# A change to a kernel

A Trainium2 kernel in Tile for eight cores. Each change is traced through the code before it is run; then its result is given, and at the end why.

## The inputs

From the reference program:

~~~python
D_MODEL = 1024
BATCH = 1
SEQ = 1024
DEPTH = 1
HEAD_DIM = 64
NSA_HEADS = 8
NSA_KV_HEADS = 2
NSA_GROUP = NSA_HEADS // NSA_KV_HEADS
CMP_BLOCK = 32
CMP_STRIDE = 16
CMP_HIDDEN = 256
SLC_BLOCK = 64
N_SELECT = 16
WINDOW = 512
NSA_Q_BLOCK = 64
N_BRANCH = 3
CONV_CHANNELS = 256
CONV_WIDTH = 31
GLA_HEADS = 4
GLA_KEY_DIM = 128
GLA_VALUE_DIM = 256
GLA_GATE_RANK = 16
GLA_TAU = 16.0
GLA_CHUNK = 64
REL_BUCKETS = 32
REL_MAX_DIST = 128
D_FF = -(-8 * D_MODEL // (3 * 256)) * 256
PLE_DIM = 256
EPS = 1e-6
NEG = -1e30
BIG = 1e30
D_MIX = NSA_HEADS * HEAD_DIM + CONV_CHANNELS + GLA_VALUE_DIM
IN_SPLITS = (
    NSA_HEADS * HEAD_DIM,
    NSA_KV_HEADS * HEAD_DIM, NSA_KV_HEADS * HEAD_DIM,
    NSA_KV_HEADS * HEAD_DIM, NSA_KV_HEADS * HEAD_DIM,
    NSA_KV_HEADS * HEAD_DIM, NSA_KV_HEADS * HEAD_DIM,
    NSA_HEADS * N_BRANCH,
    2 * CONV_CHANNELS,
    GLA_KEY_DIM, GLA_KEY_DIM, GLA_VALUE_DIM,
    GLA_GATE_RANK,
    GLA_VALUE_DIM,
)
D_IN = sum(IN_SPLITS)
~~~

The reference program's inputs, by name, type and shape, before any split over the cores:

~~~text
x: bfloat16 [1, 1024, 1024]
p: bfloat16 [1, 1, 1024, 256]
rel_bias: bfloat16 [32, 8]
mix_norm_g: bfloat16 [1, 1024]
w_in: bfloat16 [1, 1024, 2600]
w_out: bfloat16 [1, 1024, 1024]
cmp_pos_k: bfloat16 [1, 32, 64]
cmp_w1_k: bfloat16 [1, 2048, 256]
cmp_b1_k: bfloat16 [1, 256]
cmp_w2_k: bfloat16 [1, 256, 64]
cmp_pos_v: bfloat16 [1, 32, 64]
cmp_w1_v: bfloat16 [1, 2048, 256]
cmp_b1_v: bfloat16 [1, 256]
cmp_w2_v: bfloat16 [1, 256, 64]
conv_w: bfloat16 [1, 31, 256]
conv_b: bfloat16 [1, 256]
conv_ln_g: bfloat16 [1, 256]
conv_ln_b: bfloat16 [1, 256]
gla_w_alpha: bfloat16 [1, 16, 128]
gla_b_alpha: bfloat16 [1, 128]
gla_norm_g: bfloat16 [1, 256]
ffn_norm_g: bfloat16 [1, 1024]
ffn_w_gate: bfloat16 [1, 1024, 2816]
ffn_w_up: bfloat16 [1, 1024, 2816]
ffn_w_down: bfloat16 [1, 2816, 1024]
ple_norm_g: bfloat16 [1, 1024]
ple_w_gate: bfloat16 [1, 1024, 1024]
ple_w_proj: bfloat16 [1, 256, 1024]
final_norm_g: bfloat16 [1024]
~~~

## The kernel

This version passes the check below.

~~~python
import math
import numpy as np
import ml_dtypes
import concourse.bass as bass
import concourse.tile as tile
from concourse import mybir
BF = mybir.dt.bfloat16
F32 = mybir.dt.float32
ACT = mybir.ActivationFunctionType
OP = mybir.AluOpType
AX = mybir.AxisListType
ALL8 = ("core_a", "core_b", "hbm")
GROUPS = [list(range(8))]
EPS = 1e-6
NEG = -1e30
from contextlib import ExitStack
NW = 10
NL = 5
def input_shard_spec():
    return {
        "x": (None, ALL8, None),
        "p": (None, None, ALL8, None),
        "rel_bias": (None, ALL8),
        "cmp_w1_k": (None, None, ALL8),
        "cmp_w1_v": (None, None, ALL8),
        "cmp_b1_k": (None, ALL8),
        "cmp_b1_v": (None, ALL8),
    }
def _bucket(d):
    n = np.maximum(d, 0)
    nf = np.maximum(n, 1).astype(np.float32)
    large = 16 + (np.log(nf / np.float32(16)) / np.float32(math.log(8.0)) * np.float32(16)).astype(np.int32)
    return np.where(n < 16, n, np.minimum(large, 31))
def _consts():
    bf = ml_dtypes.bfloat16
    i = np.arange(128)
    ident = (i[:, None] == i[None, :]).astype(np.float32)
    j128 = (i[:, None] + i[None, :] == 127).astype(np.float32)
    j63 = (i[:, None] + i[None, :] == 62).astype(np.float32)
    wk = np.where(i[None, :] >= i[:, None], NEG, 0.0)
    wq = np.where(i[:, None] >= i[None, :], NEG, 0.0)
    same = (i[:, None] // 64) == (i[None, :] // 64)
    tri = (same & (i[:, None] <= i[None, :])).astype(np.float32)
    cb = np.concatenate([ident, j128, j63, wk, wq, tri], axis=1).astype(bf)
    lo = (same & (i[:, None] > i[None, :])).astype(np.float32)
    cf = np.concatenate([tri / 16.0, lo / 16.0], axis=1).astype(np.float32)
    d = np.arange(2048) - 1023
    b = _bucket(d)
    oh = np.zeros((33, 2048), np.float32)
    oh[b, np.arange(2048)] += 1.0
    oh[31, :] -= 1.0
    oh[:, d < 0] = 0.0
    oh[32, d < 0] = NEG
    ind = np.zeros((3, 2, 1024), np.float32)
    ind[0, 0] = 1.0
    ind[1, 1] = 1.0
    ind[2, 0, 0:63] = 1.0
    return cb, cf, oh.astype(bf), ind.astype(bf)
def kernel(tc, ins, outs):
    nc = tc.nc
    V, S, P, T, Y = nc.vector, nc.scalar, nc.gpsimd, nc.tensor, nc.sync
    cb_np, cf_np, oh_np, ind_np = _consts()
    cb_d = nc.inline_tensor(cb_np, name="c_bf")
    cf_d = nc.inline_tensor(cf_np, name="c_f32")
    oh_d = nc.inline_tensor(oh_np, name="c_oh")
    ind_d = nc.inline_tensor(ind_np, name="c_ind")
    w3 = ins["w_in"][0].rearrange("(k p) c -> p k c", p=128)
    out = outs[0]
    vtab = nc.dram_tensor("vtab", [2048], BF)
    es = ExitStack()
    es.enter_context(tc.manual_schedule())
    main = es.enter_context(tc.tile_pool(name="main", bufs=1))
    wk = es.enter_context(tc.tile_pool(name="wk", bufs=2))
    wts = es.enter_context(tc.tile_pool(name="wts", bufs=1))
    psn = [tc.tile_pool(name="psA", bufs=8, space=bass.MemoryType.PSUM)]
    psp = [psn[0].__enter__()]
    def next_psum(name, last=False):
        psn[0].__exit__(None, None, None)
        psn[0] = tc.tile_pool(name=name, bufs=8, space=bass.MemoryType.PSUM, reuse_waits="tile")
        psp[0] = es.enter_context(psn[0]) if last else psn[0].__enter__()
    at_cm = tc.tile_pool(name="attn", bufs=1)
    at_ = at_cm.__enter__()
    def bank(dt=F32, n=512, name=None, tag="bk"):
        return psp[0].tile([128, n], dt, tag=tag, bufs=2 if tag == "p2" else 1, name=name or "pst")
    def sbank(dt=F32, n=512, name=None):
        return psp[0].tile([128, n], dt, tag="b", bufs=8, name=name or "pst")
    def big(name):
        return psp[0].tile([128, 1024], F32, tag="bb", bufs=2, name=name)
    def mm(o, l, r, st, sp, skip=False):
        T.matmul(o, l, r, start=st, stop=sp, skip_group_check=skip)
    def wload(src, shape, name):
        t = wts.tile(shape, BF, tag="w", bufs=NW, name=name)
        Y.dma_start(out=t[:], in_=src)
        return t
    def colsrc(nm, c0, n):
        return ins[nm][0].rearrange("(k p) c -> p k c", p=128)[:, :, c0:c0 + n]
    zw = main.tile([128, 512], BF, name="zw")
    V.memset(zw[:], 0.0)
    def warm(n):
        pw = sbank(name="pw")
        for _ in range(n):
            mm(pw[:], zw[:, 0:128], zw[:], True, True, True)
    xown = main.tile([128, 1024], BF, name="xown")
    Y.dma_start(out=xown[:], in_=ins["x"][0])
    vecA = main.tile([128, 128], BF, name="vecA")
    V.memset(vecA[:], 0.0)
    S.dma_start(out=vecA[0:8, :], in_=ins["mix_norm_g"][0].rearrange("(a b) -> a b", b=128))
    cb = main.tile([128, 768], BF, name="cb")
    Y.dma_start(out=cb[:], in_=cb_d[:, :])
    ident, J128, J63 = cb[:, 0:128], cb[:, 128:256], cb[:, 256:384]
    WK, WQ, TRI = cb[:, 384:512], cb[:, 512:640], cb[:, 640:768]
    ident = cb[:, 0:128]
    def bcast(eng, nm, n, src):
        t = main.tile([128, n], BF, name="bc_" + nm)
        eng.dma_start(out=t[:], in_=src.to_broadcast([128, n]))
        return t
    sqk = wts.tile([64, 8, 3, 128], BF, tag="w", bufs=NW, name="sqk")
    C0 = wload(w3[:, :, 512:896], [128, 8, 384], "C0")
    C1 = wload(w3[:, :, 896:1304], [128, 8, 408], "C1")
    C2 = wload(w3[:, :, 0:512], [128, 8, 512], "C2")
    wga = main.tile([128, 8, 16], BF, name="wga")
    S.dma_start(out=wga[:], in_=w3[:, :, 2328:2344])
    vecs = main.tile([128, 128], BF, name="vecs")
    V.memset(vecs[:], 0.0)
    rel = main.tile([33, 1], BF, name="rel")
    V.memset(rel[:], 1.0)
    P.dma_start(out=rel[0:32, :], in_=ins["rel_bias"][:, :])
    oh = wk.tile([33, 2048], BF, tag="xf", bufs=3, name="oh")
    P.dma_start(out=oh[:], in_=oh_d[:, :])
    P.dma_start(out=vecs[64:126, :], in_=ins["conv_w"][0].rearrange("l (h c) -> (l h) c", h=2))
    scr = nc.dram_tensor("scr", [8, 64], BF)
    gates_n = [0]
    def gate_on(ap):
        Y.dma_start(out=scr[gates_n[0]:gates_n[0] + 1, 0:ap.shape[-1]], in_=ap)
        gates_n[0] += 1
    mhalf = main.tile([128, 8], F32, name="mhalf")
    V.memset(mhalf[:], -0.5)
    pidp = P.partition_id()
    def rstd_of(sumsq, n, scale, w=1):
        t = wk.tile([128, w], F32, tag="rs%d" % w, bufs=4, name="rs")
        V.tensor_scalar(t[:], sumsq, scale, EPS, OP.mult, OP.add)
        r = wk.tile([128, w], F32, tag="rr%d" % w, bufs=4, name="rr")
        P.tensor_tensor(r[:], t[:], mhalf[:, 0:w], OP.pow)
        return r
    KV = at_.tile([128, 2, 8, 128], BF, name="KV")
    QK = at_.tile([128, 3, 8, 128], BF, name="QK")
    Vsw = at_.tile([128, 8, 134], BF, name="Vsw")
    HR = at_.tile([64, 8, 64], BF, name="HR")
    GA = at_.tile([128, 8, 65], F32, name="GA")
    HH = at_.tile([128, 9, 2, 32], BF, name="HH")
    RN = main.tile([128, 8, 64], BF, name="RN")
    Z = at_.tile([128, 8, 128], BF, name="Z")
    Zc = at_.tile([128, 3, 128], BF, name="Zc")
    Vc = at_.tile([128, 65], BF, name="Vc")
    gvz = at_.tile([128, 2, 256], BF, name="gvz")
    qtz = at_.tile([128, 4, 128], BF, name="qtz")
    Sz = at_.tile([128, 2, 256], BF, name="Sz")
    kca = at_.tile([128, 128], BF, name="kca")
    V.memset(HH[:, 0, :, :], 0.0)
    col_cm = tc.collective(
        replica_groups=GROUPS, sems=7,
        shared_outs=[KV[:], QK[0:64], Vsw[:], HR[:], GA[:], HH[:, 1:9], RN[:]])
    col = col_cm.__enter__()
    sems = list(col.sems)
    def xch(k, o, i, acquire, **kw):
        inc = col.remote_dma_broadcast_einops(o, i, remote_sem=sems[k], **kw)
        col.wait_inc(sems[k], inc, acquire=[acquire])
    hn = wk.tile([128, 1024], BF, tag="hn", bufs=2, name="hn")
    junk = wk.tile([128, 1024], BF, tag="junk", bufs=1, name="junk")
    ss = wk.tile([128, 1], F32, tag="ss", bufs=4, name="ss")
    S.activation(junk[:], xown[:], ACT.Square, accum_out=ss[:])
    r0 = rstd_of(ss[:], 1, 1.0 / 1024)
    V.tensor_scalar(hn[:], xown[:], r0[:], None, OP.mult)
    P.dma_start(out=vecs[32:64, 0:64], in_=ins["cmp_pos_k"][0])
    P.dma_start(out=vecs[32:64, 64:128], in_=ins["cmp_pos_v"][0])
    P.dma_start(out=vecs[0:1, 0:32], in_=ins["cmp_b1_k"][0:1, :])
    P.dma_start(out=vecs[0:1, 32:64], in_=ins["cmp_b1_v"][0:1, :])
    P.dma_start(out=vecs[8:16, :], in_=ins["ffn_norm_g"][0].rearrange("(a b) -> a b", b=128))
    P.dma_start(out=vecs[16:24, :], in_=ins["ple_norm_g"][0].rearrange("(a b) -> a b", b=128))
    WB = at_.tile([128, 32, 64], BF, name="WB")
    V.memset(WB[0:64, :, 32:64], 0.0)
    V.memset(WB[64:128, :, 0:32], 0.0)
    P.dma_start(out=WB[0:64, :, 0:32], in_=ins["cmp_w1_k"][0].rearrange("(l d) h -> d l h", d=64))
    P.dma_start(out=WB[64:128, :, 32:64], in_=ins["cmp_w1_v"][0].rearrange("(l d) h -> d l h", d=64))
    def transp(h, gcols, name):
        pa_ = sbank(BF, n=1024, name="pta_" + name)
        pb_ = sbank(BF, n=1024, name="ptb_" + name)
        for k in range(8):
            o = pa_[:, k * 128:(k + 1) * 128] if k < 5 else pb_[:, (k - 5) * 128:(k - 4) * 128]
            T.transpose(o, h[:, k * 128:(k + 1) * 128], ident)
        o = wk.tile([128, 8, 128], BF, tag="hT", bufs=2, name=name)
        V.tensor_tensor(o[:, 0:5, :], pa_[:, 0:640].rearrange("p (a b) -> p a b", a=5),
                        gcols[:, 0:5].unsqueeze(2).to_broadcast([128, 5, 128]), OP.mult)
        for k in range(5, 8):
            S.activation(o[:, k, :], pb_[:, (k - 5) * 128:(k - 4) * 128], ACT.Copy, scale=gcols[:, k:k + 1])
        return o
    warm(13)
    pt = sbank(BF, name="pt_vecA")
    T.transpose(pt[:, 0:128], vecA[:], ident)
    colA = main.tile([128, 8], F32, name="colA")
    V.tensor_copy(colA[:], pt[:, 0:8])
    xT = transp(hn, colA[:], "xT")
    warm(2)
    zb = zw[64:128, :].unsqueeze(1)
    for b in range(3):
        S.activation(QK[64:128, b, :, :].rearrange("p a b -> p (a b)").rearrange("p (a b) -> p a b", a=2),
                     zb.to_broadcast([64, 2, 512]), ACT.Copy)
    V.tensor_copy(kca[:], zw[:, 0:128])
    V.memset(kca[96:97, 0:63], 1.0)
    V.tensor_copy(Zc[:].rearrange("p a b -> p (a b)"), zw[:, 0:384])
    C3 = wts.tile([128, 8, 512], BF, tag="w", bufs=NW, name="C3")
    C4 = wts.tile([128, 8, 272], BF, tag="w", bufs=NW, name="C4")
    C5 = wts.tile([128, 8, 512], BF, tag="w", bufs=NW, name="C5")
    DG = [wts.tile([128, 31, 128], BF, tag="w", bufs=NW, name="DG%d" % c) for c in range(2)]
    cols = main.tile([128, 128], F32, name="cols")
    posT = main.tile([128, 32], BF, name="posT")
    def build_dg(a, b, eng):
        for t in range(a, b):
            c = cols[:, 64 + (t % 31) * 2 + t // 31:65 + (t % 31) * 2 + t // 31]
            if eng is S:
                S.activation(DG[t // 31][:, t % 31, :], ident, ACT.Copy, scale=c)
            else:
                eng.tensor_scalar(DG[t // 31][:, t % 31, :], ident, c, None, OP.mult)
    skv = at_.tile([128, 2, 128], BF, name="skv")
    sv = at_.tile([128, 8, 134], BF, name="sv")
    def proj(o, w, c0):
        for k in range(8):
            mm(o, w[:, k, c0:c0 + o.shape[0]], xT[:, k, :], k == 0, k == 7)
    pk = [sbank(name="pkv%d" % t) for t in range(2)]
    for t in range(2):
        proj(pk[t][:, 0:128], C0, t * 128)
    V.tensor_copy(skv[0:64, 0, :], pk[0][0:64, 0:128])
    S.copy(skv[64:128, 0, :], pk[1][0:64, 0:128])
    V.tensor_copy(skv[0:64, 1, :], pk[0][64:128, 0:128])
    S.copy(skv[64:128, 1, :], pk[1][64:128, 0:128])
    xch(0, KV[:], skv[:], KV[:], repeat="R p g t -> S p g R t")
    vrow = wk.tile([1, 2048], BF, tag="xf", bufs=3, name="vrow")
    for c in range(4):
        pv = sbank(name="pv")
        mm(pv[0:1, :], rel[:], oh[:, c * 512:c * 512 + 512], True, True)
        if c % 2 == 0:
            S.copy(vrow[:, c * 512:(c + 1) * 512], pv[0:1, :])
        else:
            V.tensor_copy(vrow[:, c * 512:(c + 1) * 512], pv[0:1, :])
    S.dma_start(out=vtab[:].rearrange("(a b) -> a b", a=1), in_=vrow[:])
    HT = at_.tile([128, 256], BF, name="HT")
    HC = at_.tile([128, 1024], BF, name="HC")
    vt = vtab[:]
    V.tensor_copy(HC[:].rearrange("p (a b) -> p a b", a=2), zw[:].unsqueeze(1).to_broadcast([128, 2, 512]))
    Y.dma_start(out=HT[:], in_=bass.AP(tensor=vt.tensor, offset=896, ap=[[1, 128], [1, 256]]))
    Y.dma_start(out=HC[0:63, :], in_=bass.AP(tensor=vt.tensor, offset=0, ap=[[16, 63], [1, 1024]]))
    cf = main.tile([128, 256], F32, name="cf")
    P.dma_start(out=cf[:], in_=cf_d[:, :])
    walpha = main.tile([16, 128], BF, name="walpha")
    P.dma_start(out=walpha[:], in_=ins["gla_w_alpha"][0])
    balpha = bcast(P, "balpha", 128, ins["gla_b_alpha"][0:1, :])
    pt = sbank(BF, name="pt_vec")
    T.transpose(pt[:, 0:128], vecs[:], ident)
    V.tensor_copy(cols[:], pt[:, 0:128])
    V.tensor_copy(posT[:], cols[:, 32:64])
    V.tensor_scalar(cols[:, 64:126], cols[:, 64:126], 0.5, None, OP.mult)
    pks, pkw = sbank(name="pks"), sbank(name="pkw")
    proj(pks[:, 0:128], C0, 256)
    proj(pkw[:, 0:128], C1, 128)
    V.memset(sv[:, :, 64:65], 1.0)
    V.memset(sv[:, :, 129:130], 1.0)
    V.memset(sv[:, :, 133:134], 0.0)
    for g in range(2):
        V.tensor_copy(sqk[:, g * 4:g * 4 + 4, 1, :], pks[g * 64:g * 64 + 64, 0:128].unsqueeze(1).to_broadcast([64, 4, 128]))
        S.copy(sqk[:, g * 4:g * 4 + 4, 2, :], pkw[g * 64:g * 64 + 64, 0:128].unsqueeze(1).to_broadcast([64, 4, 128]))
    pvs, pvw = sbank(name="pvs"), sbank(name="pvw")
    for k in range(8):
        mm(pvs[:, 0:128], xT[:, k, :], C1[:, k, 0:128], k == 0, k == 7)
    for k in range(8):
        mm(pvw[:, 0:152], xT[:, k, :], C1[:, k, 256:408], k == 0, k == 7)
    pga = sbank(name="pga")
    gaT = main.tile([16, 128], BF, name="gaT")
    proj(pga[0:16, 0:128], wga, 0)
    eg = wk.tile([128, 24], F32, tag="eg", name="eg")
    S.activation(eg[:], pvw[:, 128:152], ACT.Tanh, scale=0.5)
    for g in range(2):
        V.tensor_copy(sv[:, g * 4:g * 4 + 4, 0:64], pvs[:, g * 64:g * 64 + 64].unsqueeze(1).to_broadcast([128, 4, 64]))
        S.copy(sv[:, g * 4:g * 4 + 4, 65:129], pvw[:, g * 64:g * 64 + 64].unsqueeze(1).to_broadcast([128, 4, 64]))
    V.tensor_copy(gaT[:], pga[0:16, 0:128])
    V.tensor_scalar(sv[:, :, 130:133], eg[:].rearrange("p (a b) -> p a b", a=8), 0.5, 0.5, OP.mult, OP.add)
    pla = sbank(name="pla")
    mm(pla[:, 0:128], gaT[:], walpha[:], True, True)
    xa = at_.tile([128, 128], F32, name="xa")
    ab = at_.tile([128, 128], F32, name="ab")
    la = at_.tile([128, 128], F32, name="la")
    V.tensor_tensor(xa[:], pla[:, 0:128], balpha[:], OP.add)
    V.scalar_tensor_tensor(ab[:], xa[:], -1.0, xa[:], OP.mult, OP.min)
    build_dg(0, 10, V)
    pq = [sbank(name="pq%d" % t) for t in range(2)]
    for b in range(4):
        proj(pq[b // 2][:, (b % 2) * 128:(b % 2) * 128 + 128], C2, b * 128)
    for t in range(2):
        p3 = pq[t][:, 0:256].rearrange("p (a b) -> p a b", a=2)
        for o in range(2):
            dst, src = sqk[:, 4 * t + o:4 * t + o + 3:2, 0, :], p3[o * 64:o * 64 + 64]
            if t == 0:
                V.tensor_scalar(dst, src, 0.125, None, OP.mult)
            else:
                S.activation(dst, src, ACT.Copy, scale=0.125)
    xch(1, QK[0:64], sqk[:], QK[0:64], rearrange="R p S b t -> S p b R t")
    xch(2, Vsw[:], sv[:], Vsw[:], rearrange="R p S f -> S p R f")
    S.activation(ab[:], ab[:], ACT.Exp)
    S.activation(ab[:], ab[:], ACT.Ln, bias=1.0)
    V.scalar_tensor_tensor(la[:], xa[:], 0.0, ab[:], OP.min, OP.subtract)
    V.memset(QK[64:65, 1, :, :], 1.0)
    V.memset(QK[64:66, 2, :, :], 1.0)
    V.tensor_copy(QK[64:65, 2, :, :].rearrange("p a b -> p (a b)").rearrange("p (a b) -> p a b", a=2),
                  zw[64:65, :].unsqueeze(1).to_broadcast([1, 2, 512]))
    V.tensor_copy(Z[:].rearrange("p a b -> p (a b)").rearrange("p (a b) -> p a b", a=2), zw[:].unsqueeze(1).to_broadcast([128, 2, 512]))
    V.memset(Vc[:], 0.0)
    V.memset(Vc[0:63, 64:65], 1.0)
    W2 = at_.tile([64, 8, 2, 64], BF, name="W2")
    V.memset(W2[0:32, :, 1, :], 0.0)
    V.memset(W2[32:64, :, 0, :], 0.0)
    P.dma_start(out=W2[0:32, :, 0, :], in_=ins["cmp_w2_k"][0].rearrange("(r j) d -> j r d", j=32))
    P.dma_start(out=W2[32:64, :, 1, :], in_=ins["cmp_w2_v"][0].rearrange("(r j) d -> j r d", j=32))
    gate_on(sqk[0:1, 7, 0, 0:64])
    Y.dma_start(out=C3[:], in_=w3[:, :, 1816:2328])
    Y.dma_start(out=C4[:], in_=w3[:, :, 2328:2600])
    wo = [None, None]
    def ldo(c):
        wo[c] = wload(colsrc("w_out", c * 512, 512), [128, 8, 512], "wout%d" % c)
    pown = main.tile([128, 256], BF, name="pown")
    wpp = [None]
    def ldp():
        wpp[0] = wload(ins["ple_w_proj"][0].rearrange("(k p) c -> p k c", p=128), [128, 2, 1024], "wpp")
    fg, fu, fd, wpg = [None] * 6, [None] * 6, [None] * 6, [None] * 2
    def ldg(c, ld=wload):
        n = 512 if c < 5 else 256
        fg[c] = ld(colsrc("ffn_w_gate", c * 512, n), [128, 8, n], "fg%d" % c)
    def ldu(c, ld=wload):
        n = 512 if c < 5 else 256
        fu[c] = ld(colsrc("ffn_w_up", c * 512, n), [128, 8, n], "fu%d" % c)
    def ldd(c, ld=wload):
        n = 4 if c < 5 else 2
        fd[c] = ld(ins["ffn_w_down"][0].rearrange("(k p) c -> p k c", p=128)[:, c * 4:c * 4 + n, :], [128, n, 1024], "fd%d" % c)
    pb = sbank(name="pbias")
    for l in range(32):
        mm(pb[0:64, 0:1], WB[:, l, :], posT[:, l:l + 1], l == 0, l == 31)
    hb = main.tile([64, 1], F32, name="hb")
    V.tensor_tensor(hb[:], pb[0:64, 0:1], cols[0:64, 0:1], OP.add)
    build_dg(10, 24, V)
    build_dg(31, 49, S)
    shd = at_.tile([64, 8, 64], BF, name="shd")
    V.memset(shd[:, :, 63:64], 0.0)
    KVf = KV[:].rearrange("p g a b -> p g (a b)")
    ph = sbank(name="phid")
    phv = ph[0:64, 0:126].rearrange("p (g n) -> p g n", g=2)
    for l in range(32):
        mm(phv, WB[:, l, :], KVf[:, :, l:l + 993:16], l == 0, l == 31)
    hx = wk.tile([64, 2, 63], F32, tag="hx", name="hx")
    V.tensor_scalar(hx[:], phv, hb[:], 0.5, OP.add, OP.mult)
    he = wk.tile([64, 2, 63], F32, tag="he", name="he")
    S.activation(he[:], hx[:], ACT.Tanh)
    for g in range(2):
        V.scalar_tensor_tensor(shd[:, g * 4:g * 4 + 4, 0:63], he[:, g, :].unsqueeze(1).to_broadcast([64, 4, 63]), 1.0,
                               hx[:, g, :].unsqueeze(1).to_broadcast([64, 4, 63]), OP.add, OP.mult)
    xch(3, HR[:], shd[:], HR[:], rearrange="R p S f -> S p R f")
    build_dg(24, 31, P)
    build_dg(49, 62, P)
    glag = bcast(P, "glag", 256, ins["gla_norm_g"][0:1, :])
    lng = bcast(P, "lng", 256, ins["conv_ln_g"][0:1, :])
    lnb = bcast(P, "lnb", 256, ins["conv_ln_b"][0:1, :])
    cvb = bcast(P, "cvb", 256, ins["conv_b"][0:1, :])
    P.dma_start(out=pown[:], in_=ins["p"][0, 0])
    fing = bcast(P, "fing", 1024, ins["final_norm_g"].rearrange("(a b) -> a b", a=1))
    gate_on(shd[0:1, 7, :])
    Y.dma_start(out=C5[:], in_=w3[:, :, 1304:1816])
    ldo(0)
    ldo(1)
    for t in (gvz, qtz, Sz):
        S.activation(t[:].rearrange("p a b -> p (a b)"), zw[:], ACT.Copy)
    next_psum("psB")
    G = {}
    gqk = at_.tile([128, 256], F32, name="gqk")
    gv = at_.tile([128, 256], BF, name="gv")
    gkt = at_.tile([128, 128], F32, name="gkt")
    eb = at_.tile([128, 128], F32, name="eb")
    enb = at_.tile([128, 128], F32, name="enb")
    ekd = at_.tile([128, 128], F32, name="ekd")
    kd = at_.tile([128, 128], BF, name="kd")
    qt = at_.tile([128, 128], BF, name="qt")
    kt = at_.tile([128, 128], BF, name="kt")
    sg_ = at_.tile([128, 65], F32, name="sgla")
    def gla1b():
        pfm = bank(name="pfm")
        proj(pfm[:, 0:128], C3, 0)
        proj(pfm[:, 128:256], C3, 128)
        S.copy(gqk[:], pfm[:, 0:256])
    def gla1c():
        ptk = bank(name="ptk")
        for k in range(8):
            mm(ptk[:, 0:384], xT[:, k, :], C3[:, k, 128:512], k == 0, k == 7)
        S.copy(gv[:], ptk[:, 128:384])
        S.copy(gkt[:], ptk[:, 0:128])
        P.tensor_copy(gvz[0:64, 0, :], gv[0:64, :])
        P.tensor_copy(gvz[64:128, 1, :], gv[64:128, :])
    def gla1d():
        pcu = bank(name="pcu")
        mm(pcu[:, 0:128], la[:], cf[:, 0:128], True, True)
        mm(pcu[:, 128:256], cf[:, 128:256], la[:], True, True)
        S.activation(ekd[:], pcu[:, 128:256], ACT.Exp)
        S.activation(eb[:], pcu[:, 0:128], ACT.Exp)
        S.activation(enb[:], pcu[:, 0:128], ACT.Exp, scale=-1.0)
        P.tensor_tensor(kd[:], gkt[:], ekd[:], OP.mult)
    U01 = at_.tile([128, 2, 64], F32, name="U01")
    U0 = U01[:, 0, :]
    def gla1e():
        pU = bank(name="pU")
        mm(pU[:], kd[:], gvz[:].rearrange("p a b -> p (a b)"), True, True)
        for h in range(4):
            r = slice(h * 32, h * 32 + 32)
            S.copy(U01[r, :, :], pU[:].rearrange("p (c f) -> p c f", c=2)[r, :, h * 64:h * 64 + 64])
        P.tensor_scalar(sg_[:, 0:64], U0, eb[:, 127:128], None, OP.mult)
        P.tensor_tensor(sg_[:, 0:64], sg_[:, 0:64], U01[:, 1, :], OP.add)
        P.tensor_tensor(sg_[:, 64:65], eb[:, 63:64], eb[:, 127:128], OP.mult)
        xch(4, GA[:], sg_[:], GA[:], repeat="R p f -> S p R f")
        P.tensor_scalar(qt[:], gqk[:, 0:128], 32.0 ** -0.5, None, OP.mult)
        P.tensor_tensor(qt[:], qt[:], eb[:], OP.mult)
        P.tensor_tensor(kt[:], gqk[:, 128:256], enb[:], OP.mult)
        for h in range(4):
            P.tensor_copy(qtz[h * 32:h * 32 + 32, h, :], qt[h * 32:h * 32 + 32, :])
    grg = main.tile([128, 256], F32, name="grg")
    def gla_gate():
        pgr = bank(name="pgr")
        for k in range(8):
            mm(pgr[:, 0:256], xT[:, k, :], C4[:, k, 16:272], k == 0, k == 7)
        e = wk.tile([128, 256], F32, tag="ge", name="ge")
        S.activation(e[:], pgr[:, 0:256], ACT.Tanh, scale=0.5)
        V.scalar_tensor_tensor(e[:], e[:], 1.0, pgr[:, 0:256], OP.add, OP.mult)
        P.tensor_scalar(e[:], e[:], 0.5, None, OP.mult)
        P.tensor_tensor(grg[:], e[:], glag[:], OP.mult)
    ysm = main.tile([128, 512], BF, name="ysm")
    ycv, ygl = ysm[:, 0:256], ysm[:, 256:512]
    Sx = at_.tile([128, 8, 64], F32, name="Sx")
    def gla_scan():
        P.memset(Sx[:, 0, :], 0.0)
        for n in range(7):
            P.tensor_scalar(Sx[:, n + 1, :], Sx[:, n, :], GA[:, n, 64:65], None, OP.mult)
            P.tensor_tensor(Sx[:, n + 1, :], Sx[:, n + 1, :], GA[:, n, 0:64], OP.add)
        S0 = at_.tile([128, 2, 64], F32, name="S0")
        P.tensor_copy(S0[:, 0, :], Sx[:, bass.ds(pidp, 1), :].rearrange("p o f -> p (o f)"))
        P.tensor_scalar(S0[:, 1, :], S0[:, 0, :], eb[:, 63:64], None, OP.mult)
        P.tensor_tensor(S0[:, 1, :], S0[:, 1, :], U0, OP.add)
        for h in range(4):
            r = slice(h * 32, h * 32 + 32)
            P.tensor_copy(Sz[r, :, h * 64:h * 64 + 64], S0[r, :, :])
    aT = at_.tile([128, 4, 128], BF, name="aT")
    def gla2a():
        pa = bank(name="pa")
        mm(pa[:], kt[:], qtz[:].rearrange("p a b -> p (a b)"), True, True)
        V.tensor_tensor(aT[:], pa[:].rearrange("p (a b) -> p a b", a=4), TRI.unsqueeze(1).to_broadcast([128, 4, 128]), OP.mult)
    def gla2b():
        po = bank(name="pogla")
        for c in range(2):
            mm(po[c * 64:c * 64 + 64, 0:256], qt[:, c * 64:c * 64 + 64], Sz[:, c, :], True, False, True)
        for h in range(4):
            mm(po[:, h * 64:h * 64 + 64], aT[:, h, :], gv[:, h * 64:h * 64 + 64], False, h == 3, True)
        o2 = wk.tile([128, 256], F32, tag="o2", bufs=1, name="o2")
        S.copy(o2[:], po[:, 0:256])
        osq = wk.tile([128, 256], F32, tag="osq", bufs=1, name="osq")
        P.tensor_tensor(osq[:], o2[:], o2[:], OP.mult)
        P.tensor_tensor(o2[:], o2[:], grg[:], OP.mult)
        G["o"] = (o2, osq)
    def gla2c():
        o2, osq = G["o"]
        oss = main.tile([128, 4], F32, name="oss")
        V.tensor_reduce(oss[:], osq[:].rearrange("p (a b) -> p a b", a=4), AX.X, OP.add)
        orr = rstd_of(oss[:], 4, 1.0 / 64, w=4)
        P.tensor_tensor(ygl.rearrange("p (a b) -> p a b", a=4), o2[:].rearrange("p (a b) -> p a b", a=4),
                        orr[:].unsqueeze(2).to_broadcast([128, 4, 64]), OP.mult)
    hT = main.tile([128, 2, 160], BF, name="hTc")
    def conv1():
        pc = bank(name="pconv")
        for b in range(4):
            proj(pc[:, b * 128:(b + 1) * 128], C5, b * 128)
        e = wk.tile([128, 256], F32, tag="ge", name="ce")
        S.activation(e[:], pc[:, 256:512], ACT.Tanh, scale=0.5)
        V.scalar_tensor_tensor(hT[:, :, 32:160], e[:].rearrange("p (a b) -> p a b", a=2), 1.0,
                               pc[:, 0:256].rearrange("p (a b) -> p a b", a=2), OP.add, OP.mult)
        xch(5, HH[:, 1:9], hT[:, :, 128:160], HH[:, 1:9], repeat="R p h t -> S p R h t")
        gate_on(hT[0:1, 1, 128:160])
        ldp()
        ldg(0)
        ldu(0)
        ldd(0)
        ldg(1)
        ldu(1)
    def halo():
        P.tensor_copy(hT[:, :, 0:32], HH[:, bass.ds(pidp, 1), :, :].rearrange("p o h t -> p (o h) t"))
    def conv2(h2):
        if h2 == 0:
            G["pcv"] = bank(name="pcv")
        pcv = G["pcv"]
        for l in range(31):
            mm(pcv[:, h2 * 128:(h2 + 1) * 128], hT[:, h2, 2 + l:130 + l], DG[h2][:, l, :], l == 0, l == 30)
        if h2 == 0:
            return
        ldd(1)
        ldg(2)
        cy = main.tile([128, 256], F32, name="cy")
        V.tensor_tensor(cy[:], pcv[:, 0:256], cvb[:], OP.add)
        bst = main.tile([128, 6], F32, name="bst")
        V.bn_stats(bst[:], cy[:])
        mv = main.tile([128, 2], F32, name="mv")
        V.bn_aggr(mv[:], bst[:])
        cr = rstd_of(mv[:, 1:2], 1, 1.0)
        G["cv"] = (cy, mv, cr)
    def conv3():
        cy, mv, cr = G["cv"]
        P.tensor_scalar(cy[:], cy[:], mv[:, 0:1], cr[:], OP.subtract, OP.mult)
        P.tensor_tensor(cy[:], cy[:], lng[:], OP.mult)
        P.tensor_tensor(cy[:], cy[:], lnb[:], OP.add)
        P.tensor_scalar(cy[:], cy[:], 0.5, None, OP.mult)
    def conv4():
        cy, mv, cr = G["cv"]
        e2 = wk.tile([128, 256], F32, tag="ge", name="ge2")
        S.activation(e2[:], cy[:], ACT.Tanh)
        P.tensor_scalar(e2[:], e2[:], 1.0, None, OP.add)
        P.tensor_tensor(ycv, e2[:], cy[:], OP.mult)
    gate = Vsw[:, :, 130:133]
    sn = main.tile([128, 8, 64], BF, name="sn")
    Q = [QK[:, b, :, :].rearrange("p a b -> p (a b)") for b in range(3)]
    qa, KA = Q[0], (None, Q[1], Q[2])
    def cmp_kv():
        pk = bank(name="pkc")
        for r in range(8):
            mm(pk[0:64, 0:63], W2[:, r, 0, :], HR[:, r, 0:63], r == 0, r == 7)
        for r in range(8):
            mm(pk[0:63, 64:128], HR[:, r, 0:63], W2[:, r, 1, :], r == 0, r == 7)
        V.tensor_copy(kca[0:64, 0:63], pk[0:64, 0:63])
        S.copy(Vc[0:63, 0:64], pk[0:63, 64:128])
    def cmp_max():
        pc = bank(name="pc1")
        for i in range(8):
            o = pc[:, i * 64:i * 64 + 63]
            mm(o, qa[:, i * 128:(i + 1) * 128], kca[:, 0:63], True, False, True)
            mm(o, HC[:, i * 128:(i + 1) * 128], J63[:, 0:63], False, True, True)
        pcv_ = pc[:].rearrange("p (a b) -> p a b", a=8)
        V.tensor_reduce(Zc[:, :, 96:97], pcv_[:, 5:8, 0:63], AX.X, OP.max, negate=True)
        V.tensor_reduce(Z[:, 0:5, 96:97], pcv_[:, 0:5, 0:63], AX.X, OP.max, negate=True)
        V.tensor_scalar(Z[:, 0, 96:97], Z[:, 0, 96:97], 1e20, None, OP.min)
    def cmp_row():
        pz = bank(name="pzc")
        for a in range(3):
            mm(pz[:, a * 128:a * 128 + 128], Zc[:, a, :], ident, True, True, True)
        V.tensor_copy(qa[96:97, 640:1024], pz[96:97, 0:384])
    def pass1(i, br):
        qi = qa[:, i * 128:(i + 1) * 128]
        ka = KA[br]
        j0 = 0 if br == 1 else max(0, i - 4)
        n = (i + 1 - j0) * 128
        pq = big("pq")
        for b0 in range(0, n, 512):
            b1 = min(n, b0 + 512)
            adds = []
            for j in range(j0, i + 1):
                o = (j - j0) * 128
                if b0 <= o < b1:
                    if j == i:
                        adds.append((o, HT[:, 0:128], J128))
                    elif j == i - 1:
                        adds.append((o, HT[:, 128:256], J128))
                    elif br == 2 and j == i - 4:
                        adds.append((o, ident, WQ))
            mm(pq[:, b0:b1], qi, ka[:, j0 * 128 + b0:j0 * 128 + b1], True, not adds, True)
            for t, (o, l, r) in enumerate(adds):
                mm(pq[:, o:o + 128], l, r, False, t == len(adds) - 1, True)
        V.tensor_reduce(Z[:, i, 63 + br:64 + br], pq[:, 0:n], AX.X, OP.max, negate=True)
    opair = [None]
    def maxrow(i):
        pz = bank(name="pz")
        mm(pz[:, 0:128], Z[:, i, :], ident, True, True)
        hi = 66 if i > 4 else 97
        V.tensor_copy(qa[64:hi, i * 128:(i + 1) * 128], pz[64:hi, 0:128])
    def blocks(i):
        bl = [(i, 1, j) for j in range(i + 1)] + [(i, 2, j) for j in range(max(0, i - 4), i + 1)]
        return bl + [(i, 0, 0)] if i <= 4 else bl
    def chunk(bl, ex, c):
        part = bl[c * 4:c * 4 + 4]
        pT = bank(name="pT", tag="p2")
        for t, (i, br, j) in enumerate(part):
            qi = qa[:, i * 128:(i + 1) * 128]
            o = pT[:, t * 128:(t + 1) * 128]
            add = None
            if br == 0:
                add = (J63, HC[:, i * 128:(i + 1) * 128])
                mm(o, kca[:], qi, True, False, True)
            else:
                if j == i:
                    add = (J128, HT[:, 0:128])
                elif j == i - 1:
                    add = (J128, HT[:, 128:256])
                elif br == 2 and j == i - 4:
                    add = (ident, WK)
                mm(o, KA[br][:, j * 128:(j + 1) * 128], qi, True, add is None, True)
            if add:
                mm(o, add[0], add[1], False, True, True)
        n = len(part) * 128
        S.activation(ex[:, c * 512:c * 512 + n], pT[:, 0:n], ACT.Exp)
    def pvc(bl, ex, ts):
        for t in ts:
            if t >= len(bl):
                continue
            i, br, j = bl[t]
            po = opair[0][:, (i % 2) * 195:(i % 2) * 195 + 195]
            rhs = Vc[:] if br == 0 else Vsw[:, j, (br - 1) * 65:br * 65]
            mm(po[:, br * 65:br * 65 + 65], ex[:, t * 128:(t + 1) * 128], rhs, False, br == 0, True)
    def combine(i0):
        pair = opair[0][:, 0:390].rearrange("p (a b c) -> p a b c", a=2, b=3)
        dn = wk.tile([128, 2, 3], F32, tag="dn", name="dn")
        V.tensor_scalar(dn[:], pair[:, :, :, 64:65].rearrange("p a b c -> p a (b c)"), 1e-30, None, OP.max)
        V.reciprocal(dn[:], dn[:])
        V.tensor_tensor(dn[:], dn[:], gate[:, i0:i0 + 2, :], OP.mult)
        t0 = at_.tile([128, 2, 3, 64], F32, tag="t0", bufs=2, name="t0")
        V.tensor_tensor(t0[:], pair[:, :, :, 0:64], dn[:].unsqueeze(3).to_broadcast([128, 2, 3, 64]), OP.mult)
        t1 = at_.tile([128, 2, 64], F32, tag="t1", bufs=2, name="t1")
        E = V if i0 == 0 else P
        E.tensor_tensor(t1[:], t0[:, :, 0, :], t0[:, :, 1, :], OP.add)
        E.tensor_tensor(sn[:, i0:i0 + 2, :], t1[:], t0[:, :, 2, :], OP.add)
    def ple_proj():
        ptp = sbank(BF, n=1024, name="ptp")
        for k in range(2):
            T.transpose(ptp[:, k * 128:(k + 1) * 128], pown[:, k * 128:(k + 1) * 128], ident)
        pT_ = wk.tile([128, 256], BF, tag="pT_", bufs=1, name="pT_")
        V.tensor_copy(pT_[:], ptp[:, 0:256])
        for c in range(2):
            pb2 = sbank(name="ppp")
            for k in range(2):
                mm(pb2[:], pT_[:, k * 128:(k + 1) * 128], wpp[0][:, k, c * 512:(c + 1) * 512], k == 0, k == 1)
            S.activation(pph[:, c * 512:(c + 1) * 512], pb2[:], ACT.Copy, scale=0.5)
    pph = main.tile([128, 1024], BF, name="pph")
    yT = main.tile([128, 8, 128], BF, name="yT")
    def keep(n=1):
        for _ in range(n):
            mm(opair[0][:, 0:390], zw[:, 0:128], zw[:, 0:390], False, False, True)
    fills = {
        (7, 0): [gla1b], (7, 1): [gla1c], (7, 2): [gla1d], (7, 3): [cmp_kv],
        (6, 0): [cmp_max, gla1e], (6, 1): [cmp_row], (6, 2): [conv1],
        (5, 0): [gla_gate], (5, 1): [gla2a], (5, 2): [halo],
        (4, 0): [lambda: conv2(0)], (4, 1): [lambda: conv2(1)], (4, 2): [gla_scan],
        (3, 0): [conv3], (3, 1): [gla2b],
        (2, 0): [conv4], (2, 1): [gla2c],
    }
    def p1(n):
        if 0 <= n < 16:
            pass1(7 - n // 2, 1 + n % 2)
    for n in range(4):
        p1(n)
        if n == 2:
            maxrow(7)
    maxrow(6)
    cmpl = [(7, 0, 0), (6, 0, 0), (5, 0, 0)]
    exc = at_.tile([128, 384], BF, name="exc")
    for i in range(7, -1, -1):
        bl = blocks(i)
        ex = at_.tile([128, 13 * 128], BF, tag="ex", bufs=2, name="ex")
        nch = (len(bl) + 3) // 4
        if i == 5:
            chunk(cmpl, exc, 0)
            pvc(cmpl, exc, (0, 1))
            combine(6)
        for c in range(max(nch, 2)):
            if c < nch:
                chunk(bl, ex, c)
            if c < 2:
                p1((7 - i) * 2 + 4 + c)
            for f in fills.get((i, c), []):
                f()
            if i < 5 and not (i % 2 == 1 and c == 0):
                keep()
            if c == 0 and i % 2 == 1:
                opair[0] = bank(name="po", tag="po")
                mm(opair[0][:, 0:390], ident, zw[:, 0:390], True, False, True)
            if 0 < c <= nch:
                pvc(bl, ex, range(c * 4 - 4, c * 4))
        if i > 1:
            maxrow(i - 2)
        if max(nch, 2) == nch:
            pvc(bl, ex, range(nch * 4 - 4, len(bl)))
        if i == 5:
            pvc(cmpl, exc, (2,))
        if i % 2 == 0 and i < 6:
            combine(i)
    xch(6, RN[:], sn[:], RN[:], rearrange="R p S f -> S p R f")
    col_cm.__exit__(None, None, None)
    at_cm.__exit__(None, None, None)
    late = es.enter_context(tc.tile_pool(name="late", bufs=1, reuse_waits="tile"))
    def lload(src, shape, name):
        t = late.tile(shape, BF, tag="l", bufs=NL, name=name)
        Y.dma_start(out=t[:], in_=src)
        return t
    gate_on(RN[0:1, 7, :])
    ldu(2, lload)
    ldd(2, lload)
    ldg(3, lload)
    ldu(3, lload)
    ldd(3, lload)
    ldg(4)
    ldu(4)
    ldd(4)
    ldg(5)
    ldu(5)
    ldd(5)
    for c in range(2):
        wpg[c] = wload(colsrc("ple_w_gate", c * 512, 512), [128, 8, 512], "wpg%d" % c)
    evr = [wts.tile([128, 8, 512], BF, tag="w", bufs=NW, name="evr%d" % c) for c in range(2)]
    next_psum("psC", True)
    ptz = sbank(BF, n=1024, name="ptz")
    for k in range(4):
        T.transpose(ptz[:, k * 128:(k + 1) * 128], ysm[:, k * 128:(k + 1) * 128], ident)
    V.tensor_copy(yT[:, 4:8, :], ptz[:, 0:512].rearrange("p (a b) -> p a b", a=4))
    ple_proj()
    px = [sbank(name="px%d" % c) for c in range(2)]
    for c in range(2):
        for k in range(4, 8):
            mm(px[c][:], yT[:, k, :], wo[c][:, k, :], k == 4, False)
    warm(4)
    pty = sbank(BF, n=1024, name="pty2")
    RNf = RN[:].rearrange("p a b -> p (a b)")
    for k in range(4):
        T.transpose(pty[:, k * 128:(k + 1) * 128], RNf[:, k * 128:(k + 1) * 128], ident)
    V.tensor_copy(yT[:, 0:4, :], pty[:, 0:512].rearrange("p (a b) -> p a b", a=4))
    x1 = wk.tile([128, 1024], F32, tag="xf", bufs=3, name="x1")
    junk2 = wk.tile([128, 1024], BF, tag="junk", bufs=1, name="junk2")
    def sumsq(x, c, ss):
        sl = slice(c * 512, c * 512 + 512)
        S.activation(junk2[:, sl], x[:, sl], ACT.Square, accum_out=ss[:, c:c + 1])
    def rstd2(ss):
        t = wk.tile([128, 2], F32, tag="rs2", bufs=2, name="rs2")
        V.tensor_scalar(t[:, 0:1], ss[:, 0:1], 1.0 / 1024, EPS, OP.mult, OP.add)
        V.scalar_tensor_tensor(t[:, 1:2], ss[:, 1:2], 1.0 / 1024, t[:, 0:1], OP.mult, OP.add)
        r = wk.tile([128, 1], F32, tag="rr1", bufs=4, name="rr")
        P.tensor_tensor(r[:], t[:, 1:2], mhalf[:, 0:1], OP.pow)
        return r
    ssx = main.tile([128, 6], F32, name="ssx")
    for c in range(2):
        sl = slice(c * 512, c * 512 + 512)
        for k in range(4):
            mm(px[c][:], yT[:, k, :], wo[c][:, k, :], False, k == 3)
        V.tensor_tensor(x1[:, sl], px[c][:], xown[:, sl], OP.add)
        sumsq(x1, c, ssx[:, 0:2])
    warm(8)
    r1 = rstd2(ssx[:, 0:2])
    h1 = wk.tile([128, 1024], BF, tag="hn", bufs=2, name="h1")
    V.tensor_scalar(h1[:, 0:512], x1[:, 0:512], r1[:], None, OP.mult)
    S.activation(h1[:, 512:1024], x1[:, 512:1024], ACT.Copy, scale=r1[:])
    h1T = transp(h1, cols[:, 8:16], "h1T")
    pd = [sbank(name="pd0"), sbank(name="pd1")]
    def gateup(c):
        nb = 4 if c < 5 else 2
        pgu = [sbank(name="pg"), sbank(name="pu")]
        for wt, o in ((fg[c], 0), (fu[c], 1)):
            for f in range(nb):
                for k in range(8):
                    mm(pgu[o][:, f * 128:(f + 1) * 128], wt[:, k, f * 128:(f + 1) * 128], h1T[:, k, :], k == 0, k == 7)
        sg = wk.tile([128, 512], BF, tag="sg", bufs=2, name="sg")
        S.activation(sg[:, 0:nb * 128], pgu[0][:, 0:nb * 128], ACT.Silu)
        at = wk.tile([128, 512], BF, tag="at", bufs=2, name="at")
        V.tensor_tensor(at[:, 0:nb * 128], pgu[1][:, 0:nb * 128], sg[:, 0:nb * 128], OP.mult)
        return at
    def down(c, at):
        nb = 4 if c < 5 else 2
        for f in range(nb):
            kk = c * 4 + f
            for hf in range(2):
                mm(pd[hf][:], at[:, f * 128:(f + 1) * 128], fd[c][:, f, hf * 512:(hf + 1) * 512], kk == 0, kk == 21)
    at = gateup(0)
    for c in range(1, 7):
        at2 = gateup(c) if c < 6 else None
        down(c - 1, at)
        at = at2
    col = es.enter_context(tc.collective(replica_groups=GROUPS, sems=2, shared_outs=[evr[0][:], evr[1][:]]))
    sems = list(col.sems)
    x2 = wk.tile([128, 1024], F32, tag="xf", bufs=3, name="x2")
    x2b = wk.tile([128, 1024], BF, tag="hn", bufs=2, name="x2b")
    for c in range(2):
        sl = slice(c * 512, c * 512 + 512)
        V.tensor_tensor(x2[:, sl], pd[c][:], x1[:, sl], OP.add)
        S.copy(x2b[:, sl], x2[:, sl])
    warm(6)
    x2T = transp(x2b, cols[:, 16:24], "x2T")
    for c in range(2):
        sumsq(x2, c, ssx[:, 2:4])
    r2 = rstd2(ssx[:, 2:4])
    r2h = main.tile([128, 1], F32, name="r2h")
    V.tensor_scalar(r2h[:], r2[:], 0.5, None, OP.mult)
    pgt = [sbank(name="pgt%d" % c) for c in range(2)]
    th = wk.tile([128, 1024], F32, tag="xf", bufs=3, name="th")
    x3 = wk.tile([128, 1024], F32, tag="xf", bufs=3, name="x3")
    x3g = main.tile([128, 1024], F32, name="x3g")
    for c in range(2):
        sl = slice(c * 512, c * 512 + 512)
        for k in range(8):
            mm(pgt[c][:], x2T[:, k, :], wpg[c][:, k, :], k == 0, k == 7)
        S.activation(th[:, sl], pgt[c][:], ACT.Tanh, scale=r2h[:])
        V.scalar_tensor_tensor(th[:, sl], th[:, sl], 1.0, pph[:, sl], OP.add, OP.mult)
        V.tensor_tensor(x3[:, sl], th[:, sl], x2[:, sl], OP.add)
        sumsq(x3, c, ssx[:, 4:6])
        V.tensor_tensor(x3g[:, sl], x3[:, sl], fing[:, sl], OP.mult)
    r3 = rstd2(ssx[:, 4:6])
    fin = wk.tile([128, 1024], BF, tag="hn", bufs=2, name="fin")
    ov = out[0].rearrange("(r p) f -> p r f", r=8)
    for c in range(2):
        sl = slice(c * 512, c * 512 + 512)
        if c == 0:
            V.tensor_scalar(fin[:, sl], x3g[:, sl], r3[:], None, OP.mult)
        else:
            S.activation(fin[:, sl], x3g[:, sl], ACT.Copy, scale=r3[:])
        inc = col.remote_dma_broadcast_einops(evr[c][:], fin[:, sl], remote_sem=sems[c], repeat="R p f -> S p R f")
        col.wait_inc(sems[c], inc, acquire=[evr[c][:]])
    for c in range(2):
        Y.dma_start(out=ov[:, :, c * 512:c * 512 + 512], in_=evr[c][:])
    es.close()
~~~

## The check

Each version is built for the chip and then run in the instruction-level simulator with its race detector on. The run must end, and the outputs must be finite and agree with the reference within bounds. A version can fail by a data race, a semaphore race, a deadlock, NaN or inf, wrong values, a read of memory that it has not written, or a refusal by the build. The simulator fills memory that was never written with NaN and refuses most reads of bytes that still belong to an earlier tile. Tile gives a tile its slot at its first write; tiles of one tag take their slots in the order in which the code first writes them, while other ready work may be reordered; a deadlock over slots is found when the kernel is built.

## Change 1, to the kernel above

~~~diff
--- before.py
+++ after.py
@@ -96,6 +96,8 @@
         return ins[nm][0].rearrange("(k p) c -> p k c", p=128)[:, :, c0:c0 + n]
     zw = main.tile([128, 512], BF, name="zw")
     V.memset(zw[:], 0.0)
+    ow = main.tile([128, 512], BF, name="ow")
+    V.memset(ow[:], 1.0)
     def warm(n):
         pw = sbank(name="pw")
         for _ in range(n):
@@ -201,10 +203,6 @@
     V.tensor_copy(colA[:], pt[:, 0:8])
     xT = transp(hn, colA[:], "xT")
     warm(2)
-    zb = zw[64:128, :].unsqueeze(1)
-    for b in range(3):
-        S.activation(QK[64:128, b, :, :].rearrange("p a b -> p (a b)").rearrange("p (a b) -> p a b", a=2),
-                     zb.to_broadcast([64, 2, 512]), ACT.Copy)
     V.tensor_copy(kca[:], zw[:, 0:128])
     V.memset(kca[96:97, 0:63], 1.0)
     V.tensor_copy(Zc[:].rearrange("p a b -> p (a b)"), zw[:, 0:384])
@@ -234,6 +232,7 @@
     V.tensor_copy(skv[0:64, 1, :], pk[0][64:128, 0:128])
     S.copy(skv[64:128, 1, :], pk[1][64:128, 0:128])
     xch(0, KV[:], skv[:], KV[:], repeat="R p g t -> S p g R t")
+    warm(4)
     vrow = wk.tile([1, 2048], BF, tag="xf", bufs=3, name="vrow")
     for c in range(4):
         pv = sbank(name="pv")
@@ -254,11 +253,10 @@
     walpha = main.tile([16, 128], BF, name="walpha")
     P.dma_start(out=walpha[:], in_=ins["gla_w_alpha"][0])
     balpha = bcast(P, "balpha", 128, ins["gla_b_alpha"][0:1, :])
-    pt = sbank(BF, name="pt_vec")
-    T.transpose(pt[:, 0:128], vecs[:], ident)
-    V.tensor_copy(cols[:], pt[:, 0:128])
-    V.tensor_copy(posT[:], cols[:, 32:64])
-    V.tensor_scalar(cols[:, 64:126], cols[:, 64:126], 0.5, None, OP.mult)
+    zb = zw[64:128, :].unsqueeze(1)
+    for b in range(3):
+        S.activation(QK[64:128, b, :, :].rearrange("p a b -> p (a b)").rearrange("p (a b) -> p a b", a=2),
+                     zb.to_broadcast([64, 2, 512]), ACT.Copy)
     pks, pkw = sbank(name="pks"), sbank(name="pkw")
     proj(pks[:, 0:128], C0, 256)
     proj(pkw[:, 0:128], C1, 128)
@@ -283,6 +281,11 @@
         S.copy(sv[:, g * 4:g * 4 + 4, 65:129], pvw[:, g * 64:g * 64 + 64].unsqueeze(1).to_broadcast([128, 4, 64]))
     V.tensor_copy(gaT[:], pga[0:16, 0:128])
     V.tensor_scalar(sv[:, :, 130:133], eg[:].rearrange("p (a b) -> p a b", a=8), 0.5, 0.5, OP.mult, OP.add)
+    pt = sbank(BF, name="pt_vec")
+    T.transpose(pt[:, 0:128], vecs[:], ident)
+    V.tensor_copy(cols[:], pt[:, 0:128])
+    V.tensor_copy(posT[:], cols[:, 32:64])
+    V.tensor_scalar(cols[:, 64:126], cols[:, 64:126], 0.5, None, OP.mult)
     pla = sbank(name="pla")
     mm(pla[:, 0:128], gaT[:], walpha[:], True, True)
     xa = at_.tile([128, 128], F32, name="xa")
@@ -290,7 +293,7 @@
     la = at_.tile([128, 128], F32, name="la")
     V.tensor_tensor(xa[:], pla[:, 0:128], balpha[:], OP.add)
     V.scalar_tensor_tensor(ab[:], xa[:], -1.0, xa[:], OP.mult, OP.min)
-    build_dg(0, 10, V)
+    build_dg(0, 8, V)
     pq = [sbank(name="pq%d" % t) for t in range(2)]
     for b in range(4):
         proj(pq[b // 2][:, (b % 2) * 128:(b % 2) * 128 + 128], C2, b * 128)
@@ -307,10 +310,12 @@
     S.activation(ab[:], ab[:], ACT.Exp)
     S.activation(ab[:], ab[:], ACT.Ln, bias=1.0)
     V.scalar_tensor_tensor(la[:], xa[:], 0.0, ab[:], OP.min, OP.subtract)
-    V.memset(QK[64:65, 1, :, :], 1.0)
-    V.memset(QK[64:66, 2, :, :], 1.0)
-    V.tensor_copy(QK[64:65, 2, :, :].rearrange("p a b -> p (a b)").rearrange("p (a b) -> p a b", a=2),
-                  zw[64:65, :].unsqueeze(1).to_broadcast([1, 2, 512]))
+    def fill(dst, src):
+        V.tensor_copy(dst.rearrange("p a b -> p (a b)").rearrange("p (a b) -> p a b", a=2),
+                      src.unsqueeze(1).to_broadcast([dst.shape[0], 2, 512]))
+    fill(QK[64:65, 1, :, :], ow[64:65, :])
+    fill(QK[64:66, 2, :, :], ow[64:66, :])
+    fill(QK[64:65, 2, :, :], zw[64:65, :])
     V.tensor_copy(Z[:].rearrange("p a b -> p (a b)").rearrange("p (a b) -> p a b", a=2), zw[:].unsqueeze(1).to_broadcast([128, 2, 512]))
     V.memset(Vc[:], 0.0)
     V.memset(Vc[0:63, 64:65], 1.0)
@@ -344,8 +349,6 @@
         mm(pb[0:64, 0:1], WB[:, l, :], posT[:, l:l + 1], l == 0, l == 31)
     hb = main.tile([64, 1], F32, name="hb")
     V.tensor_tensor(hb[:], pb[0:64, 0:1], cols[0:64, 0:1], OP.add)
-    build_dg(10, 24, V)
-    build_dg(31, 49, S)
     shd = at_.tile([64, 8, 64], BF, name="shd")
     V.memset(shd[:, :, 63:64], 0.0)
     KVf = KV[:].rearrange("p g a b -> p g (a b)")
@@ -361,8 +364,8 @@
         V.scalar_tensor_tensor(shd[:, g * 4:g * 4 + 4, 0:63], he[:, g, :].unsqueeze(1).to_broadcast([64, 4, 63]), 1.0,
                                hx[:, g, :].unsqueeze(1).to_broadcast([64, 4, 63]), OP.add, OP.mult)
     xch(3, HR[:], shd[:], HR[:], rearrange="R p S f -> S p R f")
-    build_dg(24, 31, P)
-    build_dg(49, 62, P)
+    build_dg(31, 46, S)
+    build_dg(16, 31, P)
     glag = bcast(P, "glag", 256, ins["gla_norm_g"][0:1, :])
     lng = bcast(P, "lng", 256, ins["conv_ln_g"][0:1, :])
     lnb = bcast(P, "lnb", 256, ins["conv_ln_b"][0:1, :])
@@ -493,18 +496,17 @@
         ldu(1)
     def halo():
         P.tensor_copy(hT[:, :, 0:32], HH[:, bass.ds(pidp, 1), :, :].rearrange("p o h t -> p (o h) t"))
+    cy = main.tile([128, 256], F32, name="cy")
     def conv2(h2):
-        if h2 == 0:
-            G["pcv"] = bank(name="pcv")
-        pcv = G["pcv"]
+        pcv = bank(name="pcv")
+        sl = slice(h2 * 128, h2 * 128 + 128)
         for l in range(31):
-            mm(pcv[:, h2 * 128:(h2 + 1) * 128], hT[:, h2, 2 + l:130 + l], DG[h2][:, l, :], l == 0, l == 30)
+            mm(pcv[:, 0:128], hT[:, h2, 2 + l:130 + l], DG[h2][:, l, :], l == 0, l == 30)
+        V.tensor_tensor(cy[:, sl], pcv[:, 0:128], cvb[:, sl], OP.add)
         if h2 == 0:
             return
         ldd(1)
         ldg(2)
-        cy = main.tile([128, 256], F32, name="cy")
-        V.tensor_tensor(cy[:], pcv[:, 0:256], cvb[:], OP.add)
         bst = main.tile([128, 6], F32, name="bst")
         V.bn_stats(bst[:], cy[:])
         mv = main.tile([128, 2], F32, name="mv")
@@ -639,13 +641,17 @@
     def keep(n=1):
         for _ in range(n):
             mm(opair[0][:, 0:390], zw[:, 0:128], zw[:, 0:390], False, False, True)
+    def keep(n=1):
+        kp = bank(name="kp")
+        for _ in range(n):
+            mm(kp[:], zw[:, 0:128], zw[:], True, True, True)
     fills = {
-        (7, 0): [gla1b], (7, 1): [gla1c], (7, 2): [gla1d], (7, 3): [cmp_kv],
-        (6, 0): [cmp_max, gla1e], (6, 1): [cmp_row], (6, 2): [conv1],
-        (5, 0): [gla_gate], (5, 1): [gla2a], (5, 2): [halo],
-        (4, 0): [lambda: conv2(0)], (4, 1): [lambda: conv2(1)], (4, 2): [gla_scan],
-        (3, 0): [conv3], (3, 1): [gla2b],
-        (2, 0): [conv4], (2, 1): [gla2c],
+        (7, 0): [gla1b, lambda: build_dg(8, 12, V)], (7, 1): [gla1c, lambda: build_dg(12, 16, V)], (7, 2): [gla1d, lambda: build_dg(46, 50, V)], (7, 3): [cmp_kv],
+        (6, 0): [cmp_max, gla1e], (6, 1): [cmp_row, conv1, lambda: build_dg(50, 54, V)], (6, 2): [lambda: build_dg(54, 62, V)],
+        (5, 0): [gla_gate], (5, 1): [gla2a], (5, 2): [halo, gla_scan],
+        (4, 0): [lambda: conv2(0)], (4, 1): [lambda: conv2(1)],
+        (3, 0): [conv3],
+        (2, 0): [conv4, gla2b], (1, 0): [gla2c],
     }
     def p1(n):
         if 0 <= n < 16:
@@ -672,13 +678,13 @@
                 p1((7 - i) * 2 + 4 + c)
             for f in fills.get((i, c), []):
                 f()
-            if i < 5 and not (i % 2 == 1 and c == 0):
-                keep()
+            keep(2)
             if c == 0 and i % 2 == 1:
                 opair[0] = bank(name="po", tag="po")
                 mm(opair[0][:, 0:390], ident, zw[:, 0:390], True, False, True)
             if 0 < c <= nch:
                 pvc(bl, ex, range(c * 4 - 4, c * 4))
+        keep(1)
         if i > 1:
             maxrow(i - 2)
         if max(nch, 2) == nch:
~~~

### Trace

1. The diff by hunk:
 - `ow` [128, 512] BF in `main`, set to 1.0.
 - The three S zero-fills of `QK[64:128]` leave their early place.
 - `warm(4)` after `xch(0)`: one more psA tile of tag "b".
 - The `QK` zero-fills reappear before `pks`; the `vecs` transpose with `cols` and `posT` leaves.
 - That transpose reappears after the gate `tensor_scalar` on `sv`.
 - `build_dg(0, 10, V)` becomes `(0, 8, V)`.
 - Memsets of `QK` rows 64 and 65 become `fill` copies from `ow` and `zw`.
 - `build_dg` calls before `shd` go; S takes 31..45 and P takes 16..30 after `xch(3)`.
 - `cy` is made outside `conv2`; each `conv2` takes its own `pcv` bank.
 - A second `keep` writes tile `kp` (tag "bk"); `fills` is rearranged.
 - `keep(2)` runs every chunk and `keep(1)` after each row.

2. `ow`: the memset precedes every use, and `fill(QK[64:66, 2, :, :], ow[64:66, :])` reads [2, 512], widened to [2, 2, 512] against a destination of the same shape. All starts are partition 64. Space: `main` comes to about 27 KB, `wts` 81,920, `wk` about 34 KB, `at_` about 57 KB, about 200,000 bytes together. Against about 208 KiB the added 1,024 bytes leave over 11 KB.

3. Do the moved zero-fills now overwrite the ones, or meet remote data? In program order S zeroes rows 64..127 of all three branches, then V writes row 64 of branch 1, rows 64..65 of branch 2, and row 64 of branch 2 back to 0. The zeroing still precedes the fills in the code, so Tile orders S before V on those bytes. The last state is branch 1 row 64 = 1, branch 2 row 64 = 0 and row 65 = 1, as the memsets gave. Remote writes go to `QK[0:64]` only; the fills start at 64. `maxrow` and `cmp_row` write `qa` rows later still, in branch 0.

4. Is `cols` or `posT` read before its new place? Between the old and new places stand `pks`, `pkw`, `pvs`, `pvw`, `pga` and the `sv` copies; they read `xT`, `C0`, `C1`, `wga`. `transp(hn, colA[:], "xT")` uses `colA`. The first `cols` reader is `build_dg(0, 8, V)`, after the 0.5 scaling; `posT` is first read for `pb`. Both come after.

5. psA has 8 slots of tag "b". Before `pt_vec` the run is pw, pv×4, pks, pkw, pvs, pvw, pga. The tile eight back is the second `pv`, whose copy to `vrow` is already written above. `pla` and the two `pq` likewise find older tiles with finished readers in the code. No reader stands behind a writer that waits for it.

6. Does every diagonal exist before its matmul? `DG[0]` holds t = 0..30: 0..7 on V early, 8..11 at (7,0), 12..15 at (7,1), 16..30 on P. `DG[1]` holds 31..61: 31..45 on S, 46..49 at (7,2), 50..53 at (6,1), 54..61 at (6,2). No gap: 31 + 31 = 62. `conv2(0)` runs at (4,0) and `conv2(1)` at (4,1), after all of them. Operands on P are `ident`, `cols` and `DG`, all SBUF.

7. Weight slots: first writes run C0, C1, C2, sqk, DG0, C3, C4, DG1, C5, wout0: ten tiles for `NW = 10`; wout1 takes a freed slot. DG1's first write moves from before `hx` to after `xch(3)` but still precedes `Y.dma_start(out=C5[:]`. The order is kept. `conv1` now queues loads at (6,1) while `DG[1]` is still being built on V; can a load waiting on Y hold up V? V's writes depend on `cols`, not on Y; loads needing a DG or C4 slot wait on Y for `conv2` and `gla_gate`, neither of which reads a queued load. No cycle.

8. PSUM in psB: "bk" 1 bank, "p2" 2, "po" 1, "bb" 2×2 = 4, total 8. Does `kp` take the sole "bk" slot while another such tile is live? The old `pcv` lived across two fills, with `keep` between. Now `conv2` computes into `pcv[:, 0:128]`, adds into `cy[:, sl]` and ends. `cmp_row` closes with its V copy before `conv1` asks for `pc`; `maxrow`, `gla2a`, `gla2b`, `cmp_kv` all read their tile before returning. `kp` has no reader and is written with `start` true. The first trip (i=7, c=0) runs `gla1b`, then V build, then `keep(2)`: `kp` waits for `S.copy(gqk...)`. At i=4 `kp` falls between the two convolution halves, which now share no tile. At i=0 the last `keep(1)` precedes only `pvc` and `combine`. The skill's PSUM page says `first_mm` clears the `has_written` bits of the whole bank it writes, on the quadrants it writes, so `kp` in its own bank leaves the sums in "po" alone.

9. Removing `keep` from `opair`: it added zeros only. The opening matmul of `ident` with `zw` still sets the 390 columns, and `pvc` accumulates onto them.

10. Are the fill keys reached? Row 7 has 13 blocks and 4 chunks; 6 has 12 and 3; 5 has 11 and 3, so (5,2) runs; 4 has 11; row 2 has 3+3+1 = 7; row 1 has 2+2+1 = 5, so (1,0) runs. All functions remain listed once.

11. Moved GLA work: `gla_scan` at (5,2) reads `GA` after `xch(4)` at (6,0), with `eb` and `U01` written at (7,2) and (6,0). Its `Sz` is first used by `gla2b` at (2,0). `gla2c` at (1,0) follows, and `ygl` is transposed after the loop. `halo` at (5,2) follows `xch(5)` at (6,1). Exchanges still run 4, 5, 6, each with its own semaphore, and each core sends before anything that waits on it.

12. `cy`: bytes 0..127 columns at (4,0), 128..255 at (4,1), then `bn_stats` on all 256; `conv3` follows at (3,0). Tag "ge" with 2 buffers is written in the order ce, ge, ge2; `ce`'s readers finish in `conv1`. The inputs `pcv` (PSUM) and `cvb` (SBUF) give VectorE one PSUM tensor, which the Trainium skill's PSUM page permits.

13. Weighing: the riskiest new access is `kp` in the single "bk" bank during every row; the split of `conv2`, with `V.tensor_tensor(cy[:, sl], pcv[:, 0:128], ...)` closing each half, keeps any live tile out of its way. The late `DG[1]` writes come second, closed by (6,2) preceding (4,1). No fault follows from the printed lines, so a pass is expected.

Verdict before the run: it passes the check (chance of passing: 85 in 100).

### Result

The version passed the check.

## Why change 1 passed

A near version deadlocked:

~~~text
concourse.bass_interp.DeadlockException: Deadlock detected!
Tile kp_1087 (needed by I-1088, InstMatmult from kernel.py::90) is waiting for a slot of tag 'bk' of pool 'psB' (bufs=1); all of that tag's slots are held by pcv_1055.
Tile fg2_1136 (needed by I-1137, InstDMACopy from kernel.py::93) is waiting for a slot of tag 'w' of pool 'wts' (bufs=10); all of that tag's slots are held by DG1_224, fd0_872, fd1_1134, fg0_868, fg1_874, fu0_870, fu1_876, wout0_548, wout1_550, wpp_866.
If the tiles on a line above must be live at the same time, raise bufs= for their tag or give some of them another tag.
[cut]
~~~

From that version to this one:

~~~diff
--- before.py
+++ after.py
@@ -497,16 +497,15 @@
     def halo():
         P.tensor_copy(hT[:, :, 0:32], HH[:, bass.ds(pidp, 1), :, :].rearrange("p o h t -> p (o h) t"))
+    cy = main.tile([128, 256], F32, name="cy")
     def conv2(h2):
-        if h2 == 0:
-            G["pcv"] = bank(name="pcv")
-        pcv = G["pcv"]
+        pcv = bank(name="pcv")
+        sl = slice(h2 * 128, h2 * 128 + 128)
         for l in range(31):
-            mm(pcv[:, h2 * 128:(h2 + 1) * 128], hT[:, h2, 2 + l:130 + l], DG[h2][:, l, :], l == 0, l == 30)
+            mm(pcv[:, 0:128], hT[:, h2, 2 + l:130 + l], DG[h2][:, l, :], l == 0, l == 30)
+        V.tensor_tensor(cy[:, sl], pcv[:, 0:128], cvb[:, sl], OP.add)
         if h2 == 0:
             return
         ldd(1)
         ldg(2)
-        cy = main.tile([128, 256], F32, name="cy")
-        V.tensor_tensor(cy[:], pcv[:, 0:256], cvb[:], OP.add)
         bst = main.tile([128, 6], F32, name="bst")
         V.bn_stats(bst[:], cy[:])
~~~

The place most easily broken is the one-bank tag "bk" of psB. `bank` gives it `bufs=1`, and the new `keep` opens its own "bk" tile with `kp = bank(name="kp")` after the fills of every chunk.

At row 4 the code runs `conv2(0)`, then `keep(2)`, then `conv2(1)` in the next chunk. In the near version `conv2` stored its tile with `G["pcv"] = bank(name="pcv")` and the second half wrote it again, so it stayed live across the keep. The message says so: `kp_1087` waits for a slot of 'bk', held by `pcv_1055`. Tiles of one tag are first written in code order, so kp waits for pcv, while `tc.manual_schedule()` keeps PE in written order and so pcv's last use behind kp: a cycle.

The second message line, `fg2_1136` waiting with `DG1_224` among the holders, is likely a consequence: the second half, which reads DG1, could not run.

In this version `pcv = bank(name="pcv")` stands in each call, and `V.tensor_tensor(cy[:, sl], pcv[:, 0:128], cvb[:, sl], OP.add)` reads it out before return. The half sums wait in `cy`, which is SBUF. The other "bk" tiles in the fills are likewise read out before their function returns. Before the change `keep` wrote `opair[0]`, so it asked for no "bk" slot.

The trace in hindsight. Step 8 decided it: it named the single "bk" bank, the old pcv across two fills, and the split that ends each half in `cy`. That is the cause the near version's message shows.

One false detail in step 8: "the last `keep(1)` precedes only `pvc` and `combine`". At i=0 there are 1+1+1 = 3 blocks, so nch is 1 and `max(nch, 2) == nch` is false; the pvc already ran at c=1, and only `combine(0)` follows among the attention calls. Step 12 also writes "bytes 0..127 columns" where it means columns 0..127: `cy` is F32, so each half is 512 bytes per partition. Neither slip touches the verdict.

The pass settles the doubts on slot order, moved fills, late `DG[1]` writes and space for the simulator and build. No run on the chip is shown.

To carry over. When a new tile is opened on a tag with `bufs=1` between two calls, check that no older tile of that tag is still to be used by the later call; here each half must be read out before the next keep.
